# A change to a kernel

A Trainium2 kernel in raw Bass. Each change is traced through the code before it is run; then its result is given, and at the end why.

## The inputs

From the reference program:

~~~python
D_MODEL = 1024
BATCH = 1
SEQ = 256
DEPTH = 2
HEAD_DIM = 64
N_Q_HEADS = 8
N_KV_HEADS = 2
GQA_GROUP = N_Q_HEADS // N_KV_HEADS
ATTN_WIDTH = N_Q_HEADS * HEAD_DIM
KV_WIDTH = N_KV_HEADS * HEAD_DIM
N_CONV_GROUPS = 8
CONV_WIDTH = N_CONV_GROUPS * HEAD_DIM
MIX_WIDTH = ATTN_WIDTH + CONV_WIDTH
CONV_K = 3
WINDOW = 128
BLOCK = 128
D_FF = 2816
NORM_EPS = 1e-6
Q_END = ATTN_WIDTH
K_END = Q_END + KV_WIDTH
V_END = K_END + KV_WIDTH
CB_END = V_END + CONV_WIDTH
CC_END = CB_END + CONV_WIDTH
CH_END = CC_END + CONV_WIDTH
IN_WIDTH = CH_END
DEPTH_2 = 1
N_META = 16
GRID_W = 64
EPS = 1e-6
MLA_HEADS = 8
MLA_NOPE = 128
MLA_ROPE = 64
MLA_V = 128
MLA_Q_RANK = 256
MLA_KV_RANK = 256
MLA_WIDTH = MLA_HEADS * MLA_V
ROPE_BASE = 10000.0
Q_BLOCK = 128
NA_HEADS = 16
NA_HEAD_DIM = 64
NA_WIDTH = NA_HEADS * NA_HEAD_DIM
NA_WIN_R = 8
NA_WIN_C = 16
D_INNER = MLA_WIDTH + NA_WIDTH
IN_SIZES = (MLA_Q_RANK, MLA_KV_RANK, MLA_ROPE, MLA_WIDTH, NA_WIDTH, NA_WIDTH, NA_WIDTH, NA_WIDTH)
def setup_inputs(seed=0):
    out = dict(first_inputs(seed))
    for name, value in second_inputs(seed + 1).items():
        if name != "x":
            out[name + "_2"] = value
    return out
def setup_inputs(seed=0):
    import zlib
    import numpy as np
    out = dict(_drawn_inputs(seed))
    spreads = {}
    factors = {'attn_sink': 4.513,
     'norm_w_2': 6.012,
     'q_lat_norm_w_2': 8.0,
     'kv_lat_norm_w_2': 8.0,
     'mla_qn_w_2': 8.0,
     'mla_qpe_w_2': 8.0,
     'mla_kn_w_2': 8.0,
     'mla_kpe_w_2': 8.0,
     'na_q_norm_w_2': 8.0,
     'na_k_norm_w_2': 8.0,
     'na_meta_bias_2': 3.65}
    for name, (base, spread) in spreads.items():
        noise = np.random.default_rng([zlib.crc32(name.encode()), seed]).standard_normal(out[name].shape)
        drawn = base * np.exp(spread * noise) if base else spread * noise
        out[name] = jnp.asarray(drawn.astype(out[name].dtype))
    for name, factor in factors.items():
        out[name] = (out[name] * factor).astype(out[name].dtype)
    return out
~~~

## The kernel

This version passes the check below. Parts that the changes do not touch are left out, as marked.

~~~python
from contextlib import ExitStack
import numpy as np
import concourse.bass as bass
from concourse import mybir
F32 = mybir.dt.float32
F32R = mybir.dt.float32r
ACT = mybir.ActivationFunctionType
ALU = mybir.AluOpType
AX_X = mybir.AxisListType.X
P = 128
D = 1024
KT = D // P
T = 256
META = 16
TM = T + META
LAYERS = 2
FF = 2816
FT = FF // P
EPS = 1e-6
MASKED = -1e30
HEADS, HD, BLK = 8, 64, 128
QT = HEADS * HD // P
CT = 4
MH, MN, MR = 8, 128, 64
NH = 16
GW, WR, WC = 64, 4, 16
QC, KC = 32, 40
HS = TM + 48
KW = KC * WR
NW = META + KW
NK = META + T + META
EDGE = META + 16 * WR
RELR, RELC = 15, 31
SLOTS = 4
PRIME = 1
LEAD = SLOTS - 1
PT8 = 8 * P
ASIDE = {('gu1', 1): 48, ('gu1', 2): 8, ('gu2', 1): 48, ('gu2', 2): 40, ('qkv', 1): 16}
HALF = FT // 2
PTD = HALF * P
GU, DN, QKV, CONV, WOUT = 2 * FT, 2 * KT, QT + 2, 3 * CT, KT
W8_LAYER = 2 * GU + QKV + CONV + WOUT
# ... lines 43 to 46 left out
        self.pieces, self.start, self.before, self.w8, self.cols = pieces, start, before, w8, cols
# ... lines 48 to 51 left out
def plan_layer():
    phases, before, w8 = {}, [0] * SLOTS, 0
    for name, pieces, start, cols in (
        ("gu1", GU, 0, PT8), ("dn1", DN, 0, PTD), ("qkv", QKV, 0, PT8), ("conv", CONV, 0, PT8),
        ("wout", WOUT, CONV % SLOTS, PT8), ("gu2", GU, 0, PT8), ("dn2", DN, 0, PTD),
    ):
        phases[name] = Phase(pieces, start, list(before), w8, cols)
        before = [b + u for b, u in zip(before, slot_uses(pieces, start))]
# ... lines 60 to 62 left out
PHASES, LAYER_USES = plan_layer()
def tile_at(phase, i):
    return ASIDE.get((phase, i), 0)
MLA_PIECES = 2 + 1 + 2 + 2 + 2 + 2 + 1 + 8
NA_PIECES = 24
FILL = 8 + 8
FILL0 = MLA_PIECES + NA_PIECES
SECOND = FILL0 + FILL + 8
def mla_outputs():
    outs, piece = [], 0
    for kinds in ([("kv", 0)], [("kv", 1)], [("kpe", 0)], [("ql", 0)], [("ql", 1)], [("gate", 0)],
                  [("uv", t) for t in range(3)], [("kn", h) for h in range(4)], [("gate", 1)],
                  [("kn", h) for h in range(4, 8)], [("gate", 2)], [("uv", 3 + t) for t in range(3)],
                  [("qn", h) for h in range(4)], [("gate", 3)], [("qn", h) for h in range(4, 8)], [("gate", 4)],
                  [("qpe", j) for j in range(MH // 2)], [("gate", 5)], [("gate", 6)], [("gate", 7)]):
# ... lines 78 to 81 left out
    base = MLA_PIECES
    outs = [("naq", j, base + j) for j in range(8)]
    outs += [("nak", j, base + 8 + j) for j in range(8)]
    outs += [("nav", 4 * c + f, base + 16 + 4 * c + 3) for c in range(2) for f in range(4)]
    return outs
# ... lines 87 to 93 stand in the diff
G_NORM = 0
G_CONV = G_NORM + 8 * KT
G_SINK = G_CONV + LAYERS * CT * 3
G_HEAD = G_SINK + LAYERS * HEADS
HEAD_GAIN = {"kv": 0, "ql": 2, "kn": 4, "qn": 5, "kpe": 6, "qpe": 7, "naq": 8, "nak": 9}
SMALL = G_HEAD + 10
def build(nc, xT, metaT, w8, wd, small, mats, btab, rope, colmask, metabias, relbias, out):
    with ExitStack() as ctx:
# ... lines 102 to 106 left out
        raw = sb("w_raw", [P, SLOTS, PTD])
# ... lines 108 to 120 left out
        pr_all = sb("probs", [P, 4 * TM])
        PT = sb("probs_T", [P, 4, 3 * BLK])
        S, Pr = (a[:, 0:6 * BLK].rearrange("p (s c) -> p s c", s=2) for a in (s_all, pr_all))
        S4, Pr4 = (a[:].rearrange("p (s c) -> p s c", s=4) for a in (s_all, pr_all))
        Sn = s_all[:, 0:4 * NW].rearrange("p (s c) -> p s c", s=4)
        Prn = pr_all[:, 0:8 * BLK].rearrange("p (s c) -> p s c", s=4)
# ... lines 127 to 133 left out
        nm = sb("neg_max", [P, 2 * NH])
        sums = sb("row_sums", [P, 2 * NH])
# ... lines 136 to 140 left out
        ident, ones64, rot = mat[:, 0, :], mat[:, 1, :], mat[:, 2, :]
# ... lines 142 to 159 left out
            ylo = sb("y_lo", [P, 16 * T], F32R, second)
# ... lines 161 to 167 left out
            sgate = sb("silu_all", [P, 8, T], F32, second)
# ... lines 169 to 177 left out
        KEYS = (0, BLK, TM - BLK)
        latw = {"kv": (0, TM, HS), "ql": (QL0, T, T)}
        bank = [ctx.enter_context(nc.psum_tensor(f"bank{i}", [P, 512], F32)) for i in range(8)]
        SCORE, SCORES, TRANS, OUT, SUM, XSUM = 4, (4, 5), (6, 7), 1, 7, 6
# ... lines 182 to 184 left out
        w_used = [sem(f"w_used{s}") for s in range(SLOTS)]
# ... lines 186 to 206 left out
        sc_done, nm_done, sink_set = sem("sc_done"), sem("nm_done"), sem("sink_set")
        exp_done, den_done, rec_done = sem("exp_done"), sem("den_done"), sem("rec_done")
        tr_done, pt_done, pv_done = sem("tr_done"), sem("pt_done"), sem("pv_done")
        pn_done = sem("pn_done")
# ... lines 211 to 215 left out
        pj_done, pj_taken = sem("pj_done"), sem("pj_taken")
        rot_done, rt_done, rope_done = sem("rot_done"), sem("rt_done"), sem("rope_done")
        rel_loaded = [sem(f"rel_loaded{p}") for p in range(4)]
        rel_ready = sem("rel_ready")
        nav_copied, nav_turned = sem("nav_copied"), sem("nav_turned")
        silu_all = sem("silu_all_done")
        th_done = sem("th_done")
        fill_taken = sem("fill_taken")
        y_done, y_hi, y_lo = sem("y_done"), sem("y_hi_done"), sem("y_lo_done")
        res_done, stored = sem("res_done"), sem("stored")
        block = ctx.enter_context(nc.Block())
        def uses(phase, i, layer, lap=0):
            ph = PHASES[phase]
            return layer * LAYER_USES[ph.slot(i)] + lap + (ph.uses(i) + PRIME)
        def uses0(n):
            return n + PRIME
        def uses2(i):
            return LAYERS * LAYER_USES[i % SLOTS] + i // SLOTS + (1 + PRIME)
        def unit(v0, step, hh):
# ... lines 235 to 240 stand in the diff
                eng.wait_ge(w_used[piece % SLOTS], uses2(piece))
            else:
                eng.wait_ge(pj_done, mid_outputs(outs, n))
        def fill_out(m):
            return bank[6 + m % 2][:, 0:T]
# ... lines 246 to 252 stand in the diff
            at = 0 if v % 4 < 2 else NK - NW - EDGE
            return Prn[:, v % 4, at:at + NW]
        def value_tiles(b):
            return ((0, EDGE, 0), (1, P, EDGE)) if b == 0 else ((1, P, 0), (2, EDGE, P))
        C_LOADS = 16 * 6
        @block.sync
        def _(sp):
            for s in raw_full:
                sp.sem_inc(s, 16 * PRIME)
            for p in range(2):
                half = slice(p * KT // 2, (p + 1) * KT // 2)
                sp.dma_start(x[:, half, 0:T], xT[:, half]).then_inc(x_loaded[p], 16)
            def load(src, cols, slot, count):
                sp.wait_ge(lo_ready[slot], count - 1)
                sp.dma_start(raw[:, slot, 0:cols], src).then_inc(raw_full[slot], 16)
            def load_phase(name, l, ffn=None):
                ph = PHASES[name]
                def piece(i, j):
                    src = w8[l * W8_LAYER + (ph.w8 + i) + j * SLOTS] if ffn is None else \
                        wd[l * (2 * DN) + (ffn * DN + i) + j * SLOTS]
                    load(src, ph.cols, ph.slot(i), uses(name, i, l, j))
                if name == "conv":
                    for i, (jj, kind) in enumerate(CONV_ORDER):
                        load(w8[l * W8_LAYER + (ph.w8 + 3 * jj + kind)], ph.cols, ph.slot(i), uses(name, i, l))
                    return
                with sp.Fori(0, ph.pieces // SLOTS) as j:
# ... lines 279 to 282 left out
            with sp.Fori(0, LAYERS) as l:
                load_phase("gu1", l)
                load_phase("dn1", l, 0)
                load_phase("qkv", l)
                load_phase("conv", l)
# ... lines 288 to 296 stand in the diff
            sp.wait_ge(stored, 16 * KT)
        @block.gpsimd
        def _(pool):
            pool.sem_inc(y_step, PRIME)
            pool.memset(ones[:], 1.0).then_inc(const_set, 1)
            pool.memset(u[:, 0:2], 0.0).then_inc(const_set, 1)
            def add_squares(q, weighted=False):
                for k in range(KT - 1):
                    pool.wait_ge(sq_done[k % 2], q * 4 + k // 2 + 1)
                    if weighted:
                        dst = wsq if k else wacc
                        if k:
                            pool.wait_ge(wsq_step, 2 * k - 1)
                        pool.tensor_scalar(dst, sq[:, k % 2, 0:T], w6[:, k:k + 1], None, ALU.mult).then_inc(wsq_step, 1)
# ... lines 311 to 316 left out
                    if weighted and k:
                        pool.wait_ge(wsq_step, 2 * k)
                        pool.tensor_tensor(wacc, wacc, wsq, ALU.add).then_inc(wsq_step, 1)
            def final_gains():
# ... lines 321 to 323 left out
                pool.tensor_scalar(w6, w6, EPS, None, ALU.add).then_inc(fin_set, 1)
# ... lines 325 to 350 left out
            for l in range(LAYERS):
# ... lines 352 to 354 left out
                for jj in range(CT):
                    c = l * CT + jj
                    tap = [sml[:, at:at + 1] for at in range(G_CONV + 3 * c, G_CONV + 3 * c + 3)]
                    pool.wait_ge(u_done, c + (1 + PRIME))
                    if c > 1:
                        pool.wait_ge(m_done, c - 1 + PRIME)
                    yj = ya[:, jj % 2]
                    for n, at in enumerate((yj, yb[:], yc[:])):
                        pool.tensor_scalar(at, u[:, 2 - n:T + 2 - n], tap[2 - n], None, ALU.mult).then_inc(y_step, 1)
                    pool.wait_ge(y_step, c * 6 + (3 + PRIME))
                    pool.tensor_tensor(yb[:], yb[:], yc[:], ALU.add).then_inc(y_step, 1)
                    pool.wait_ge(y_step, c * 6 + (4 + PRIME))
                    pool.tensor_tensor(yj, yj, yb[:], ALU.add).then_inc(y_step, 1)
                    pool.wait_ge(y_step, c * 6 + (5 + PRIME))
# ... lines 369 to 372 left out
                if l == LAYERS - 1:
                    pool.tensor_copy(w6_last, w6[:, KT - 1:KT].broadcast_to([P, P])).then_inc(w6_set, 1)
                add_squares(3 * l + 3, l == LAYERS - 1)
            pool.wait_ge(fx_done, KT)
            pool.wait_ge(c_loaded, C_LOADS)
# ... lines 378 to 397 stand in the diff
                pool.tensor_copy(rel[:, two, at_meta:at_meta + META], metab[:, 2 * p:2 * p + 2, :])
                pool.wait_ge(rel_loaded[b], 64 * (step // 2 + 1))
                grid = raw[:, two, PT8:PT8 + T].rearrange("p h (r k) -> p h k r", r=WR)
                k0 = (GW - KC) * b
                for hh in range(2):
                    mask = cmask[:, b].unsqueeze(2).broadcast_to([P, KC, WR])
                    ins = pool.tensor_tensor(rel[:, s0 + hh, at:at + KW].rearrange("p (k r) -> p k r", r=WR),
                                             grid[:, hh, k0:k0 + KC], mask, ALU.add)
                    ins.then_inc(rel_ready, 1)
        @block.scalar
        def _(act):
            for s in (*hi_ready, *silu_done, pt_done):
                act.sem_inc(s, PRIME)
            act.dma_start(sml[:], small).then_inc(g_loaded, 16)
            def split(slot, cols, count, at=0):
                act.wait_ge(raw_full[slot], count * 16)
                act.wait_ge(w_used[slot], count - 1)
                act.activation(whi[:, slot, at:at + cols], raw[:, slot, 0:cols], ACT.Copy).then_inc(hi_ready[slot], 1)
# ... lines 416 to 422 left out
            def square(p, src):
                act.activation(sq[:, p, 0:src.shape[-1]], src, ACT.Square).then_inc(sq_done[p], 1)
# ... lines 425 to 567 left out
            def split2(piece):
                if piece < SECOND:
                    split(piece % SLOTS, PT8, uses2(piece))
            def gate_tanh(j, b):
                if 2 <= j < 8:
                    act.wait_ge(silu_all, j - 1)
                elif j >= 10:
                    act.wait_ge(fill_taken, j - 9)
                act.activation(sg[:, j % 2], b, ACT.Tanh, scale=0.5).then_inc(th_done, 1)
            def y_high(y):
                act.wait_ge(y_done, y + 1)
                act.activation(yhi[:, y * T:(y + 1) * T], g32[:, y % 2], ACT.Copy).then_inc(y_hi, 1)
            def nav_copy(outs, i):
# ... lines 581 to 584 left out
                b, dst = bank[out_bank(outs, i)], PT[:, j % 2]
# ... lines 586 to 589 left out
            def projections(outs, st):
                for n in range(len(outs) + 4):
# ... lines 592 to 604 left out
                    if g is not None and outs[st["groups"][g][0]][0] in latw:
                        for i in st["groups"][g]:
                            kind, k, _ = outs[i]
                            c = st["latent"][i]
                            act.wait_ge(pj_taken, st["n0"] + i + 1)
                            off, wid, step = latw[kind]
                            act.activation(yhi[:, off + k * step:off + k * step + wid], h32[:, c, 0:wid],
                                           ACT.Copy).then_inc(h_hi, 1)
                    i = n - LAG
                    g = st["done_at"].get(i)
                    if g is not None:
                        members = st["groups"][g]
                        kind = outs[members[0]][0]
                        m = st["normed"][members[-1]]
                        act.wait_ge(sq_used[m % 2], m // 2 + 1)
                        if g - st["g0"] >= 2:
                            act.wait_ge(pj_taken, st["n0"] + st["groups"][g - 2][-1] + 1)
# ... lines 622 to 665 stand in the diff
        def _(dve):
            for s in (*lo_ready, *gate_scaled, *up_scaled, *g_mul, *x_ready, cc_done, u_done, m_done):
                dve.sem_inc(s, PRIME)
            def split(slot, cols, count, at=0):
                dve.wait_ge(hi_ready[slot], count)
                dve.tensor_tensor(wlo[:, slot, at:at + cols], raw[:, slot, 0:cols],
                                  whi[:, slot, at:at + cols].bitcast(F32), ALU.subtract).then_inc(lo_ready[slot], 1)
            def split_ahead(name, nxt, l, i, j=0, last=True):
                ph, t = PHASES[name], i + LEAD
                if last and t >= ph.pieces:
# ... lines 676 to 881 left out
            def split2(piece):
                if piece < SECOND:
                    split(piece % SLOTS, PT8, uses2(piece))
# ... lines 885 to 890 left out
            def silu(count, j, gate, taken):
                dve.wait_ge(th_done, count + 1)
                dve.scalar_tensor_tensor(out=sgate[:, j], in0=sg[:, count % 2], scalar=1.0, in1=gate,
                                         op0=ALU.add, op1=ALU.mult).then_inc(taken, 1)
            def y_product(y, o):
                if y >= 2:
                    dve.wait_ge(y_lo, y - 1)
                dst, gate = g32[:, y % 2], sgate[:, y % 8]
                if y >= 8:
                    o = o.rearrange("p (c r) -> p r c", r=WR)
                    dst, gate = (a.rearrange("p (r c) -> p r c", r=WR) for a in (dst, gate))
                dve.scalar_tensor_tensor(out=dst, in0=o, scalar=0.5, in1=gate,
                                         op0=ALU.mult, op1=ALU.mult).then_inc(y_done, 1)
            def y_low(y):
                dve.wait_ge(y_hi, y + 1)
                dve.tensor_tensor(ylo[:, y * T:(y + 1) * T], g32[:, y % 2],
                                  yhi[:, y * T:(y + 1) * T].bitcast(F32), ALU.subtract).then_inc(y_lo, 1)
            def projections(outs, st):
                for n in range(len(outs) + LAG + 3):
# ... lines 910 to 926 left out
                    if g is not None and outs[st["groups"][g][0]][0] in latw:
                        for i in st["groups"][g]:
                            kind, k, _ = outs[i]
# ... lines 930 to 936 left out
                    if g is not None:
                        dve.wait_ge(rstd_done, 8 + g + 1)
                        for i in st["groups"][g]:
                            kind, k, _ = outs[i]
# ... lines 941 to 963 left out
                            ins.then_inc(pj_taken, 1)
                    i = n - LAG - 2
                    if 0 <= i < len(outs) and outs[i][0] == "nav":
                        j = outs[i][1]
                        dve.wait_ge(nav_turned, j + 1)
                        dve.tensor_copy(V[:, :, j * P:(j + 1) * P],
                                        bank[out_bank(outs, i)][:, 0:3 * P].rearrange("p (t c) -> p t c", t=3))\
                           .then_inc(pj_taken, 1)
                    i = n - LAG
                    if 0 <= i < len(outs):
                        kind, k, _ = outs[i]
                        if kind == "uv":
                            c, tt = divmod(k, 3)
                            wait_output(dve, outs, i)
                            v_out, v_in = V[:, tt, c * 512:(c + 1) * 512], bank[out_bank(outs, i)][:]
                            if tt < 2:
                                dve.tensor_copy(v_out, v_in).then_inc(pj_taken, 1)
                            else:
                                dve.tensor_scalar(v_out, v_in, vmask[:], None, ALU.mult).then_inc(pj_taken, 1)
                        if kind == "gate":
                            wait_output(dve, outs, i)
                            dve.tensor_copy(sgate[:, k], bank[i % 4][:, 0:T]).then_inc(pj_taken, 1)
                    for piece in pieces[1:] + late:
# ... lines 987 to 1047 stand in the diff
                dve.wait_ge(w_used[piece % SLOTS], uses2(piece))
                dve.wait_ge(fill_taken, FILL)
                dve.tensor_tensor(x[:, o, 0:T], bank[o % 4][:, 0:T], x[:, o, 0:T], ALU.add)\
                   .then_inc(res_done, 1)
        @block.tensor
        def _(pe):
            for s in w_used:
                pe.sem_inc(s, PRIME)
            def product(o, slot, t, xh, xl, first, last, n=P, at=0):
                h, lo = (w[:, slot, at + t * P:at + (t + 1) * P] for w in (whi, wlo))
# ... lines 1058 to 1062 left out
            def tile8(o, slot, n=T, at=0):
                for k in range(KT):
                    mm = product(o, slot, k, *hcols(k, n), k == 0, k == KT - 1, at=at)
                mm.then_inc(w_used[slot], 1)
            def first_pair(name, ready, q):
                for k in (*range(KT - 1), KT - 1):
                    for o in (1, 0) if k == KT - 1 else (0,):
# ... lines 1070 to 1072 left out
                        mm = product(bank[o][:, 0:T], o, k, *hcols(k), k == 0, k == KT - 1, at=tile_at(name, o))
# ... lines 1074 to 1229 left out
            def begin(piece):
                pe.wait_ge(lo_ready[piece % SLOTS], uses2(piece))
# ... lines 1232 to 1237 left out
            def run(outs, n, st_n0):
# ... lines 1239 to 1274 left out
                elif kind == "uv":
# ... lines 1276 to 1280 left out
                    for i in range(2):
# ... lines 1282 to 1285 left out
                        mm = pe.matmul(o[:], yhi[:, c:c + P], wl, start=False, stop=i == 1)
                else:
                    f = k % 4
                    def values(kp_, ft):
                        s = (piece - 3 + kp_) % SLOTS
                        b = bank[out_bank(outs, n - f + ft)][:, 0:TM]
                        for i in range(2):
                            at = i * 512 + ft * P
# ... lines 1294 to 1297 left out
                            mm = pe.matmul(b, wl, xh, start=False, stop=kp_ == 3 and i == 1)
                        return mm
                    if f == 0:
                        for kp_ in range(3):
                            begin(piece - 3 + kp_)
                            for ft in range(4):
                                if kp_ == 0 and k == 0 and ft == 3:
                                    pe.wait_ge(pj_taken, st_n0 + n - 2)
                                mm = values(kp_, ft)
# ... lines 1307 to 1310 left out
                    mm = values(3, f)
# ... lines 1312 to 1323 left out
            def projections(outs, st):
                for n in range(len(outs) + LAG + 2):
                    if n < len(outs):
                        if n >= 4:
                            pe.wait_ge(pj_taken, st["n0"] + min(n - 3, 16 if outs is NA else n))
# ... lines 1329 to 1331 left out
                    if outs is NA and n == LAG:
                        pe.wait_ge(y_done, 8)
# ... lines 1334 to 1336 left out
                    i = n - LAG - 1
                    if i in st["ropes"]:
                        c, nt = st["ropes"][i], TOKENS[outs[i][0]]
                        pe.wait_ge(pj_taken, st["n0"] + i + 1)
                        if c >= 1:
# ... lines 1342 to 1438 stand in the diff
                    mm = product(o, slot, k, yhi[:, y], ylo[:, y], k == 0, k == KT - 1)
                mm.then_inc(w_used[slot], 1)
# ... lines 1441 to 1455 stand in the diff
                if o >= 4:
                    pe.wait_ge(res_done, o - 3)
                y_tiles(bank[o % 4][:, 0:T], piece % SLOTS, 8)
def out_bank(outs, n):
    return (4, 5, 0, 1, 2, 3, 6, 7)[outs[n][1]] if outs[n][0] == "nav" else n % 4
def ends_piece(outs, n):
    return n + 1 == len(outs) or outs[n + 1][2] != outs[n][2]
def mid_outputs(outs, n):
    before = 0 if outs is MLA else sum(not ends_piece(MLA, i) for i in range(len(MLA)))
# ... lines 1465 to 1468 left out
    for n, (kind, k, piece) in enumerate(outs):
# ... lines 1470 to 1484 left out
MLA, NA = mla_outputs(), na_outputs()
# ... lines 1486 to 1535 left out
    taken = dict.fromkeys(kinds, 0)
    for n, (kind, _, _) in enumerate(MLA):
# ... lines 1538 to 1542 left out
    w8, wd = np.concatenate(pieces, 0), np.concatenate(downs, 0)
# ... lines 1544 to 1572 left out
    bias = a["na_rel_bias_2"][0].reshape(NH, -1)
    at = [((np.arange(6)[None, :, None] + 5 - half) * RELC + WC - 1 + c[None, None, :] - c[:, None, None])
          for half in range(2)]
    rel = bias[:, np.concatenate(at, 0)]
# ... lines 1577 to 1591 left out
~~~

## The check

Each version is built for the chip and then run in the instruction-level simulator with its race detector on. The run must end, and the outputs must be finite and agree with the reference within bounds. A version can fail by a data race, a semaphore race, a deadlock, NaN or inf, wrong values, a read of memory that it has not written, or a refusal by the build. The simulator fills memory that was never written with NaN and refuses most reads of bytes that still belong to an earlier tile.

## Change 1, to the kernel above

~~~diff
--- before.py
+++ after.py
@@ -87,7 +87,7 @@
 CONV_ORDER = [(0, 0), (0, 1), (0, 2), (1, 0), (1, 1), (1, 2), (2, 0), (2, 1), (3, 0), (3, 1), (2, 2), (3, 2)]
 MIX_ORDER = [0, QT, 1, QT + 1, 2, 3, QT + 2, QT + 3]
 LAG = 1
-EARLY = (5, 3)
+EARLY = 7
 WARM = 16
 NORM_WIDTH = {"kv": 256, "kpe": 64, "ql": 256, "kn": 128, "qn": 128, "qpe": 64, "naq": 64, "nak": 64}
 TOKENS = {"kv": TM, "kpe": TM, "ql": T, "kn": TM, "qn": T, "qpe": T, "naq": T, "nak": TM, "gate": T}
@@ -235,6 +235,8 @@
             return v0 + 2 * step + hh
         U0 = LAYERS * HEADS
         STEPS0 = LAYERS * QT
+        NA0 = U0 + 2 * MH
+        PAIRS = NH // 2
         def wait_output(eng, outs, n):
             piece = outs[n][2]
             if ends_piece(outs, n):
@@ -246,7 +248,8 @@
         def conv_bank(jj, kind):
             return bank[2 if (jj, kind) == (CT - 2, 2) else (2, 3, 0)[kind]][:, 0:T]
         def score_bank(step, hh, mla):
-            return bank[2 * (step % 2) + hh][:, 0:TM] if mla else bank[hh][:, 0:NW]
+            at = step % 2 * NW
+            return bank[2 * (step % 2) + hh][:, 0:TM] if mla else bank[hh][:, at:at + NW]
         def key_window(b):
             return slice(0, NW) if b == 0 else slice(NK - NW, NK)
         def probs_window(v):
@@ -288,9 +291,26 @@
                 load_phase("wout", l)
                 load_phase("gu2", l)
                 load_phase("dn2", l, 1)
-            with sp.Fori(0, SECOND // SLOTS) as j:
+            def load2(piece):
+                load(w8[LAYERS * W8_LAYER + piece], PT8, piece % SLOTS, uses2(piece))
+            def load_bias(step):
+                p, b, s0 = step // 2, step % 2, 2 * (step % 2)
+                if step >= 2:
+                    sp.wait_ge(rel_ready, 2 * (step - 1))
+                for r in range(WR):
+                    t, c = r // 2, r % 2 * GW + QC * b
+                    src = relbias[2 * p:2 * p + 2, c:c + QC, 2 - 2 * t:6 - 2 * t, :].rearrange("h c r k -> c h (r k)")
+                    sp.dma_start(raw[r::WR, s0:s0 + 2, PT8:PT8 + T], src).then_inc(rel_loaded[b], 16)
+            with sp.Fori(0, FILL0 // SLOTS) as j:
                 for r in range(SLOTS):
                     load(w8[(LAYERS * W8_LAYER + r) + j * SLOTS], PT8, r, uses2(r) + j)
+            load_bias(0)
+            load_bias(1)
+            for piece in range(FILL0, SECOND):
+                load2(piece)
+                step = piece - FILL0 - LEAD
+                if 2 <= step < NH:
+                    load_bias(step)
             for o in range(KT):
                 sp.wait_ge(res_done, o + 1)
                 sp.dma_start(out[o], x[:, o, 0:T]).then_inc(stored, 16)
@@ -378,20 +398,9 @@
             pool.wait_ge(tr_done, U0 + 2 * MH)
             pool.memset(Prn[:, 0:2, NW:EDGE + P], 0.0)
             pool.memset(Prn[:, 2:4, 0:NK - NW - EDGE], 0.0)
-            def load_bias(step):
-                p, b, s0 = step // 2, step % 2, 2 * (step % 2)
-                if step >= 2:
-                    pool.wait_ge(rel_ready, 2 * (step - 1))
-                for r in range(WR):
-                    t, c = r // 2, r % 2 * GW + QC * b
-                    src = relbias[2 * p:2 * p + 2, c:c + QC, 2 - 2 * t:6 - 2 * t, :].rearrange("h c r k -> c h (r k)")
-                    pool.dma_start(raw[r::WR, s0:s0 + 2, PT8:PT8 + T], src).then_inc(rel_loaded[b], 16)
-            load_bias(0)
             for step in range(NH):
                 p, b, s0 = step // 2, step % 2, 2 * (step % 2)
                 two = slice(s0, s0 + 2)
-                if step + 1 < NH:
-                    load_bias(step + 1)
                 if step >= 2:
                     pool.wait_ge(nm_done, U0 + 2 * MH + 2 * (step - 1))
                 at_meta, at = (0, META) if b == 0 else (KW, 0)
@@ -622,44 +631,55 @@
                         rstd(bank[6 + g % 2][:, 0:TOKENS[kind]], g % 2, NORM_WIDTH[kind], TOKENS[kind], 8 + g + 1)
                     for piece in pieces[1:] + late:
                         split2(piece + LEAD)
-            def probs_T(v0, step, cols):
-                for hh in range(2):
-                    v = unit(v0, step, hh)
-                    act.wait_ge(tr_done, U0 + v + 1)
-                    act.activation(PT[:, v % 4, 0:cols], bank[4 + hh][:, 0:cols], ACT.Copy).then_inc(pt_done, 1)
-            def attention(v0, steps, mla):
-                for i in range(steps + 3):
-                    if not mla and 2 <= i < steps + 2:
-                        probs_T(v0, i - 2, 2 * BLK)
-                    if i < steps:
+            def exps(v, src, dst, scale):
+                act.wait_ge(nm_done, U0 + v + 1)
+                act.activation(dst, src, ACT.Exp, bias=nm[:, v % 32:v % 32 + 1], scale=scale,
+                               accum_out=sums[:, v % 32:v % 32 + 1]).then_inc(exp_done, 1)
+            def mla_attention():
+                for i in range(MH + 3):
+                    if i < MH:
                         for hh in range(2):
-                            v = unit(v0, i, hh)
-                            act.wait_ge(nm_done, U0 + v + 1)
-                            src = score_bank(i, hh, True) if mla else Sn[:, v % 4]
-                            dst = Pr4[:, v % 4] if mla else probs_window(v)
-                            act.activation(dst, src, ACT.Exp, bias=nm[:, v % 32:v % 32 + 1],
-                                           scale=1.0 if mla else -1.0, accum_out=sums[:, v % 32:v % 32 + 1])\
-                               .then_inc(exp_done, 1)
-                    if mla and i < steps:
+                            v = unit(0, i, hh)
+                            exps(v, score_bank(i, hh, True), Pr4[:, v % 4], 1.0)
                         gate_tanh(i, sgate[:, i])
-                    if mla and 1 <= i <= steps:
-                        probs_T(v0, i - 1, 3 * BLK)
-                    if not mla and i < FILL:
-                        split2(FILL0 + i + LEAD)
-                    if not mla and i < 8:
-                        act.wait_ge(w_used[(FILL0 + i) % SLOTS], uses2(FILL0 + i))
-                        gate_tanh(8 + i, fill_out(i))
+                    if 1 <= i <= MH:
+                        for hh in range(2):
+                            v = unit(0, i - 1, hh)
+                            act.wait_ge(tr_done, U0 + v + 1)
+                            act.activation(PT[:, v % 4], bank[4 + hh][:, 0:3 * BLK], ACT.Copy).then_inc(pt_done, 1)
                     p = (i - 3) // 2
                     if i >= 3 and i % 2:
-                        for y in (2 * p, 2 * p + 1) if mla else (8 + p,):
+                        for y in (2 * p, 2 * p + 1):
                             y_high(y)
+            def pair_gate(m):
+                if m < 8:
+                    act.wait_ge(w_used[(FILL0 + m) % SLOTS], uses2(FILL0 + m))
+                    gate_tanh(8 + m, fill_out(m))
+            def pair_probs_T(p):
+                for hh in range(2):
+                    act.wait_ge(tr_done, NA0 + 2 * p + hh + 1)
+                    act.activation(PT[:, hh::2, 0:2 * BLK], bank[4 + hh][:].rearrange("p (t c) -> p t c", t=2),
+                                   ACT.Copy).then_inc(pt_done, 1)
+            def na_attention():
+                for p in range(PAIRS):
+                    if p >= 1:
+                        pair_gate(2 * p - 1)
+                    split2(FILL0 + 2 * p + LEAD)
+                    for v in range(2 * MH + 4 * p, 2 * MH + 4 * p + 4):
+                        exps(v, Sn[:, v % 4], probs_window(v), -1.0)
+                    if p >= 1:
+                        y_high(8 + p - 1)
+                    pair_gate(2 * p)
+                    split2(FILL0 + 2 * p + 1 + LEAD)
+                    pair_probs_T(p)
+                y_high(8 + PAIRS - 1)
             projections(MLA, ST_MLA)
             act.preload_act_table_set("exp_and_others")
-            attention(0, MH, True)
+            mla_attention()
             act.preload_act_table_set("natural_log_exp_and_others")
             projections(NA, ST_NA)
             act.preload_act_table_set("exp_and_others")
-            attention(2 * MH, NH, False)
+            na_attention()
             for piece in range(FILL0 + FILL, SECOND):
                 split2(piece + LEAD)
         @block.vector
@@ -987,61 +1007,74 @@
                         split2(piece + LEAD)
                     if outs is MLA and 8 <= n < 8 + KT:
                         final_x(n - 8)
-            def neg_max(v0, step, mla):
-                for hh in range(2):
-                    v = unit(v0, step, hh)
-                    c, scores = v % 32, score_bank(step, hh, mla)
-                    dve.wait_ge(sc_done, U0 + v + 1)
-                    if mla:
-                        dve.tensor_reduce(nm[:, c:c + 1], scores, AX_X, ALU.max, negate=True).then_inc(nm_done, 1)
-                    else:
-                        i = v - v0
-                        dve.wait_ge(rel_ready, i + 1)
-                        dve.tensor_tensor_reduce(Sn[:, v % 4], scores, rel[:, i % 4], -1.0, 3.0e38, ALU.add, ALU.min,
-                                                 nm[:, c:c + 1]).then_inc(nm_done, 1)
-            def normalise(v0, step, mla):
-                v = unit(v0, step, 0)
+            def normalise(v, probs):
                 c = v % 32
                 dve.wait_ge(exp_done, U0 + v + 2)
                 dve.reciprocal(rec[:, c:c + 2], sums[:, c:c + 2]).then_inc(rec_done, 1)
                 dve.wait_ge(rec_done, STEPS0 + v // 2 + 1)
                 for hh in range(2):
-                    pr = Pr4[:, (v + hh) % 4] if mla else probs_window(v + hh)
+                    pr = probs(v + hh)
                     dve.tensor_scalar(pr, pr, rec[:, c + hh:c + hh + 1], None, ALU.mult).then_inc(pn_done, 1)
-            def attention(v0, steps, mla):
-                for i in range(steps + 3):
-                    if 1 <= i <= steps:
-                        normalise(v0, i - 1, mla)
-                    if i < steps:
-                        neg_max(v0, i, mla)
-                    if mla and i < steps:
+            def mla_attention():
+                for i in range(MH + 3):
+                    if 1 <= i <= MH:
+                        normalise(unit(0, i - 1, 0), lambda v: Pr4[:, v % 4])
+                    if i < MH:
+                        for hh in range(2):
+                            c = unit(0, i, hh)
+                            dve.wait_ge(sc_done, U0 + c + 1)
+                            dve.tensor_reduce(nm[:, c:c + 1], score_bank(i, hh, True), AX_X, ALU.max, negate=True)\
+                               .then_inc(nm_done, 1)
                         silu(i, i, sgate[:, i], silu_all)
-                    if not mla and 1 <= i <= FILL:
-                        split2(FILL0 + i - 1 + LEAD)
-                    m = i - 1
-                    if not mla and 0 <= m < 8:
-                        silu(8 + m, m, fill_out(m), fill_taken)
-                    elif not mla and 8 <= m < FILL:
-                        piece, o = FILL0 + m, m - 8
-                        dve.wait_ge(w_used[piece % SLOTS], uses2(piece))
-                        dve.tensor_tensor(x[:, o, 0:T], fill_out(m), x[:, o, 0:T], ALU.add).then_inc(fill_taken, 1)
                     if i >= 4 and i % 2 == 0:
-                        p = (i - 4) // 2
-                        for y in (2 * p, 2 * p + 1) if mla else (8 + p,):
+                        for y in (i - 4, i - 3):
                             y_low(y)
                     if i >= 3 and i % 2:
                         p = (i - 3) // 2
-                        if mla:
-                            dve.wait_ge(pv_done, U0 + unit(v0, i - 2, 1) + 1)
-                            for hh in range(2):
-                                y_product(2 * p + hh, bank[6 + p % 2][:, hh * T:(hh + 1) * T])
-                        else:
-                            dve.wait_ge(pv_done, U0 + unit(v0, i - 2, 1) + 1)
-                            y_product(8 + p, bank[2 + p % 2][:, 0:T])
+                        dve.wait_ge(pv_done, U0 + unit(0, i - 2, 1) + 1)
+                        for hh in range(2):
+                            y_product(2 * p + hh, bank[6 + p % 2][:, hh * T:(hh + 1) * T])
+            def pair_neg_max(p):
+                for t in range(2):
+                    for hh in range(2):
+                        i = 4 * p + 2 * t + hh
+                        c = (2 * MH + i) % 32
+                        if t == 0:
+                            dve.wait_ge(sc_done, NA0 + 4 * p + 3 + hh)
+                        dve.wait_ge(rel_ready, i + 1)
+                        dve.tensor_tensor_reduce(Sn[:, i % 4], score_bank(t, hh, False), rel[:, i % 4], -1.0, 3.0e38,
+                                                 ALU.add, ALU.min, nm[:, c:c + 1]).then_inc(nm_done, 1)
+            def taken(m):
+                piece = FILL0 + m
+                if m < 8:
+                    silu(8 + m, m, fill_out(m), fill_taken)
+                else:
+                    dve.wait_ge(w_used[piece % SLOTS], uses2(piece))
+                    dve.tensor_tensor(x[:, m - 8, 0:T], fill_out(m), x[:, m - 8, 0:T], ALU.add).then_inc(fill_taken, 1)
+            def pair_output(p):
+                dve.wait_ge(pv_done, NA0 + 4 * p + 4)
+                y_product(8 + p, bank[2 + p % 2][:, 0:T])
+            def na_attention():
+                for p in range(PAIRS):
+                    if p >= 1:
+                        taken(2 * p - 1)
+                    pair_neg_max(p)
+                    if p >= 1:
+                        pair_output(p - 1)
+                    split2(FILL0 + 2 * p + LEAD)
+                    for t in range(2):
+                        normalise(unit(2 * MH, 2 * p + t, 0), probs_window)
+                    taken(2 * p)
+                    if p >= 1:
+                        y_low(8 + p - 1)
+                    split2(FILL0 + 2 * p + 1 + LEAD)
+                taken(FILL - 1)
+                pair_output(PAIRS - 1)
+                y_low(8 + PAIRS - 1)
             projections(MLA, ST_MLA)
-            attention(0, MH, True)
+            mla_attention()
             projections(NA, ST_NA)
-            attention(2 * MH, NH, False)
+            na_attention()
             for o in range(8):
                 piece = FILL0 + FILL + o
                 split2(piece + LEAD)
@@ -1342,97 +1375,112 @@
                             pe.wait_ge(rt_done, c)
                         pe.matmul(bank[SCORE][:, 0:nt], rot, S[:, c % 2, 0:nt], start=True, stop=True)\
                           .then_inc(rot_done, 1)
-            def scores(v0, step, mla):
+            def mla_scores(step):
                 p, tok = step // 2, slice(step % 2 * P, (step % 2 + 1) * P)
                 for hh in range(2):
-                    v, o = unit(v0, step, hh), score_bank(step, hh, mla)
-                    if mla:
-                        if step >= 2:
-                            pe.wait_ge(exp_done, U0 + v - 3)
-                        pe.matmul(o, qn[:, 2 * p + hh, tok], kn[:, 2 * p + hh, :], start=True, stop=False)
-                    else:
-                        if step >= 1:
-                            pe.wait_ge(nm_done, U0 + v - 1)
-                        r = slice(hh * HD, (hh + 1) * HD)
-                        pe.matmul(o, qn[r, p, tok], kna[r, p, key_window(step % 2)], start=True, stop=True)\
-                          .then_inc(sc_done, 1)
-                for hh in range(2) if mla else ():
-                    r, o = slice(hh * MR, (hh + 1) * MR), score_bank(step, hh, True)
-                    pe.matmul(o, qp[r, p, tok], kp[r, :], start=False, stop=True).then_inc(sc_done, 1)
-            def transposes(v0, step, mla):
+                    if step >= 2:
+                        pe.wait_ge(exp_done, U0 + unit(0, step, hh) - 3)
+                    pe.matmul(score_bank(step, hh, True), qn[:, 2 * p + hh, tok], kn[:, 2 * p + hh, :], start=True, stop=False)
                 for hh in range(2):
-                    v = unit(v0, step, hh)
+                    r = slice(hh * MR, (hh + 1) * MR)
+                    pe.matmul(score_bank(step, hh, True), qp[r, p, tok], kp[r, :], start=False, stop=True).then_inc(sc_done, 1)
+            def mla_transposes(step):
+                for hh in range(2):
+                    v = unit(0, step, hh)
                     pe.wait_ge(pn_done, U0 + v + 1)
                     if step >= 1:
                         pe.wait_ge(pt_done, U0 + v - 1 + PRIME)
-                    for n, c in enumerate(KEYS if mla else (0, EDGE if step % 2 == 0 else P)):
-                        src = Pr4[:, v % 4, c:c + BLK] if mla else Prn[:, v % 4, c:c + BLK]
-                        tr = pe.transpose(bank[4 + hh][:, n * BLK:(n + 1) * BLK], src, ident)
+                    for n, c in enumerate(KEYS):
+                        tr = pe.transpose(bank[4 + hh][:, n * BLK:(n + 1) * BLK], Pr4[:, v % 4, c:c + BLK], ident)
                     tr.then_inc(tr_done, 1)
-            def values_of(v0, step, mla):
+            def mla_values(step):
                 p, t = step // 2, step % 2
                 if t == 0 and p >= 2:
-                    pe.wait_ge(y_done, 2 * p - 2 if mla else 8 + p - 1)
-                def value(n, hh):
-                    v, h = unit(v0, step, hh), 2 * p + hh
-                    if mla:
-                        at, rows, tile, last = hh * T + t * P, P, n, n == 2
-                        o, w = bank[6 + p % 2][:, at:at + P], V[:, tile, h * P:(h + 1) * P]
+                    pe.wait_ge(y_done, 2 * p - 2)
+                for hh in range(2):
+                    v, h, at = unit(0, step, hh), 2 * p + hh, hh * T + t * P
+                    pe.wait_ge(pt_done, U0 + v + (1 + PRIME))
+                    for n in range(3):
+                        mm = pe.matmul(bank[6 + p % 2][:, at:at + P], V[:, n, h * P:(h + 1) * P],
+                                       PT[:, v % 4, n * BLK:(n + 1) * BLK], start=n == 0, stop=n == 2)
+                    mm.then_inc(pv_done, 1)
+            def mla_attention():
+                for i in range(MH + 2):
+                    if i < MH:
+                        mla_scores(i)
+                    if i >= 2:
+                        mla_values(i - 2)
+                    if 1 <= i <= MH:
+                        mla_transposes(i - 1)
+            def pair_scores(p):
+                for t in range(2):
+                    for hh in range(2):
+                        if t == 0 and p >= 1:
+                            pe.wait_ge(nm_done, NA0 + 4 * p - 1 + hh)
+                        r = slice(hh * HD, (hh + 1) * HD)
+                        pe.matmul(score_bank(t, hh, False), qn[r, p, t * P:(t + 1) * P], kna[r, p, key_window(t)],
+                                  start=True, stop=True).then_inc(sc_done, 1)
+            def pair_transposes(p):
+                for hh in range(2):
+                    pe.wait_ge(pn_done, NA0 + 4 * p + 3 + hh)
+                    for t in range(2):
+                        for n, c in enumerate((0, P if t else EDGE)):
+                            at = (2 * t + n) * BLK
+                            tr = pe.transpose(bank[4 + hh][:, at:at + BLK], Prn[:, 2 * t + hh, c:c + BLK], ident)
+                    tr.then_inc(tr_done, 1)
+            def pair_values(p):
+                if p >= 2:
+                    pe.wait_ge(y_done, 8 + p - 1)
+                pe.wait_ge(pt_done, NA0 + 2 * p + (2 + PRIME))
+                if p == 0:
+                    pe.wait_ge(pj_taken, len(MLA) + len(NA))
+                for t in range(2):
+                    for n, (tile, rows, _) in enumerate(value_tiles(t)):
+                        for hh in range(2):
+                            h = 2 * p + hh
+                            mm = pe.matmul(bank[2 + p % 2][hh * HD:(hh + 1) * HD, t * P:(t + 1) * P],
+                                           V[0:rows, tile, h * HD:(h + 1) * HD],
+                                           PT[0:rows, 2 * t + hh, n * BLK:(n + 1) * BLK], start=n == 0, stop=n == 1)
+                            if n == 1:
+                                mm.then_inc(pv_done, 1)
+            def fill(m, ks):
+                piece = FILL0 + m
+                if ks[0] == 0:
+                    begin(piece)
+                    if m >= 2:
+                        pe.wait_ge(fill_taken, m - 1)
                     else:
-                        tile, rows, _ = value_tiles(t)[n]
-                        last = n == 1
-                        o = bank[2 + p % 2][hh * HD:(hh + 1) * HD, t * P:(t + 1) * P]
-                        w = V[0:rows, tile, h * HD:(h + 1) * HD]
-                    mm = pe.matmul(o, w, PT[0:rows, v % 4, n * BLK:(n + 1) * BLK], start=n == 0, stop=last)
-                    if last:
-                        mm.then_inc(pv_done, 1)
-                if mla:
-                    for hh in range(2):
-                        pe.wait_ge(pt_done, U0 + unit(v0, step, hh) + (1 + PRIME))
-                        for n in range(3):
-                            value(n, hh)
-                else:
-                    pe.wait_ge(pt_done, U0 + unit(v0, step, 1) + (1 + PRIME))
-                    if step == 0:
-                        pe.wait_ge(pj_taken, len(MLA) + len(NA))
-                    for n in range(2):
-                        for hh in range(2):
-                            value(n, hh)
-            def fill(m):
-                piece = FILL0 + m
-                begin(piece)
-                if m >= 2:
-                    pe.wait_ge(fill_taken, m - 1)
-                else:
-                    pe.wait_ge(pj_taken, len(MLA) + 23 + m)
-                if m == 8:
-                    pe.wait_ge(y_lo, 8)
-                for k in range(KT):
+                        pe.wait_ge(pj_taken, len(MLA) + 23 + m)
+                    if m == 8:
+                        pe.wait_ge(y_lo, 8)
+                for k in ks:
                     xh, xl = hcols(k) if m < 8 else (yhi[:, k * T:(k + 1) * T], ylo[:, k * T:(k + 1) * T])
                     mm = product(fill_out(m), piece % SLOTS, k, xh, xl, k == 0, k == KT - 1)
-                mm.then_inc(w_used[piece % SLOTS], 1)
+                if ks[-1] == KT - 1:
+                    mm.then_inc(w_used[piece % SLOTS], 1)
             def last_pair(o, k):
                 slot, y = (FILL0 + FILL + o) % SLOTS, slice((8 + k) * T, (9 + k) * T)
                 if k == 0:
                     begin(FILL0 + FILL + o)
-                    pe.wait_ge(nm_done, U0 + 2 * MH + 2 * NH)
+                    pe.wait_ge(nm_done, NA0 + 2 * NH)
                 pe.wait_ge(y_lo, 8 + k + 1)
                 mm = product(bank[o][:, 0:T], slot, k, yhi[:, y], ylo[:, y], k == 0, k == KT - 1)
                 if k == KT - 1:
                     mm.then_inc(w_used[slot], 1)
-            def attention(v0, steps, mla):
-                for i in range(steps + 2):
-                    if i < steps:
-                        scores(v0, i, mla)
-                        if not mla:
-                            fill(i)
-                    elif not mla:
-                        for k in range(EARLY[i - steps]):
-                            last_pair(i - steps, k)
-                    if i >= 2:
-                        values_of(v0, i - 2, mla)
-                    if 1 <= i <= steps:
-                        transposes(v0, i - 1, mla)
+            def na_attention():
+                for p in range(PAIRS):
+                    pair_scores(p)
+                    if p >= 1:
+                        pair_values(p - 1)
+                    fill(2 * p, range(KT))
+                    fill(2 * p + 1, range(KT // 2))
+                    pair_transposes(p)
+                    fill(2 * p + 1, range(KT // 2, KT))
+                for k in range(EARLY):
+                    last_pair(0, k)
+                pair_values(PAIRS - 1)
+                for k in range(EARLY):
+                    last_pair(1, k)
             def y_tiles(o, slot, y0):
                 for k in range(KT):
                     y = slice((y0 + k) * T, (y0 + k + 1) * T)
@@ -1441,15 +1489,13 @@
             projections(MLA, ST_MLA)
             pe.wait_ge(rope_done, 1 + MH // 2)
             pe.wait_ge(pj_taken, len(MLA))
-            attention(0, MH, True)
+            mla_attention()
             projections(NA, ST_NA)
             pe.wait_ge(pj_taken, len(MLA) + 20)
-            attention(2 * MH, NH, False)
-            pe.wait_ge(fill_taken, FILL)
-            for k in range(KT):
+            na_attention()
+            for k in range(EARLY, KT):
                 for o in range(2):
-                    if k >= EARLY[o]:
-                        last_pair(o, k)
+                    last_pair(o, k)
             for o in range(2, 8):
                 piece = FILL0 + FILL + o
                 begin(piece)
~~~

### Trace

1. The hunks in order.
 - `EARLY = 7` replaces a pair.
 - `NA0`, `PAIRS` are new counts.
 - `score_bank` puts two steps side by side in banks 0 and 1.
 - `load_bias` moves from the Pool queue to SP, among the piece loads (`raw` tail, `rel_loaded`, `rel_ready`).
 - Pool loses its loads.
 - ACT attention splits into an MLA and a pair form (`PT`, `Prn`, `pt_done`, `th_done`).
 - DVE does the same (`Sn`, `nm`, `sgate`, `g32`, `fill_taken`).
 - PE does the same (banks 0 to 7, `sc_done`, `tr_done`, `pv_done`) and loses `pe.wait_ge(fill_taken, FILL)`.

2. Constants: U0=16, NA0=32, PAIRS=8, NW=176, NK=288, EDGE=80, FILL0=20+24=44, FILL=16, SECOND=68. `Fori(0, FILL0 // SLOTS)` makes 11 trips and covers 44 pieces; the Python loop covers 44 to 67. No piece is lost.

3. Bias loads. They write `raw` columns 1024 to 1279 of 1408. The dn2 pieces used those columns, but each slot's first MLA load waits on `lo_ready`, so their splits are done. Reuse waits `rel_ready` 2(step-1), which Pool reaches after adding step-2. `rel_loaded[b]` is shared by step and step+2, and that same wait follows the earlier Pool wait. Closed.

4. Can SP deadlock? `load_bias(2p+1)` follows the load of piece 44+2p+4, which waits for the split of piece 44+2p, done at the end of pair p-2. It also waits `rel_ready` 4p; Pool's step 2p-1 needs `nm_done` 32+4(p-1), from pair p-2. For p=1 and p=7 everything awaited lies in an earlier pair. Closed.

5. Scores. 2*176=352 columns fit a bank. Each matmul is a whole group, so the second `start=True` clears only bits, as the Trainium skill's PSUM page says. DVE waits `sc_done` 32+4p+3+hh: count 3 is t1 hh0, so bank 0 is complete; 4 completes bank 1. PE returns to them after `nm_done` 32+4p-1+hh, that is, 4(p-1)+3 and 4(p-1)+4, when both windows have been read. At p=0 `pj_taken` +20 covers the nav outputs in banks 4, 5, 0 and 1. Closed.

6. Transposes. `pn_done` 32+4p+3+hh covers t0 and t1 of that head. Banks 4 and 5 are rewritten with no direct `pt_done` wait; is ACT still copying? `pair_values(p-1)` stands before on PE and waits `pt_done` 32+2p+PRIME, all copies of p-1. For p=0 the MLA values waited likewise. `PT[:, hh::2, 0:256]` receives columns (2t+n)*128, which is what the value matmuls read. ACT overwrites it after `tr_done` 32+2p+hh+1, issued behind the previous values; matmuls complete in order. Closed.

7. Values. `pv_done` gains four a pair, and DVE waits 32+4p+4. Bank 2+p%2 is reused after `y_done` 8+p-1, which includes the output of p-2. At p=0 all 24 NA outputs are awaited. Closed.

8. Softmax buffers. `Sn` is rewritten in pair p after both normalises of p-1 waited `exp_done`. `Prn` is rewritten by ACT after `pair_probs_T(p-1)` waited both `tr_done` counts. `nm`, `sums` and `rec` columns run 16..31, 0..15 consistently. `rec_done` 8+v//2+1 matches one increment per normalise. Closed.

9. Fills and queue order. `fill(2p+1)` waits `fill_taken` 2p, given by `taken(2p-1)` at the start of pair p, after `fill(2p-1)`. DVE's `pair_output(p-1)` needs PE values that stand before `fill(2p)`. ACT's `y_high(8+p-1)` follows `exps`, whose maxima DVE emits first. At the end, `last_pair(0, k)` for k<7 needs `y_lo` up to 15, given in pair 7 without values(7). Pieces 60 and 61 are split in pairs 6 and 7. No cycle.

10. Same-engine hazards on DVE. `y_product` reads `gate = sgate[:, y % 8]`, written by `silu(8 + m, m, ...)` on the same engine. The Trainium skill's VectorE page states that the DRAIN does not make a same-engine read-after-write safe without a semaphore, though one intervening op hid it in the measured case. The kernel orders such pairs explicitly: `dve.wait_ge(fill_taken, FILL)` before the final `x` add, and `dve.wait_ge(y_lo, y - 1)` before `g32` is rewritten. Which wait orders `sgate` in the new sequence?

11. The old sequence: `y_product(8)` came at i=3, after `silu(10, 2)`. That waited `th_done` 11, and `gate_tanh(10)` had `act.wait_ge(fill_taken, j - 9)` = 1, so silu 0 was known complete. In MLA the chain through `silu_all` is similar: silu(3) implies silus 0 and 1.

12. The new sequence at p=1: `pair_output(0)` reads `sgate[:, 0]`, written by `taken(0)` in pair 0, which raises `fill_taken` to 1. The DVE waits in between:
 - split of piece 48 waits `hi_ready`; ACT there waits `raw_full` and `w_used`.
 - `taken(1)` waits `th_done` 10; `gate_tanh(9)` takes neither branch, since `2 <= j < 8` and `j >= 10` are both false.
 - `pair_neg_max(1)` waits `sc_done` and `rel_ready`, which depend on `nm_done` from pair 0, before `taken(0)`.
 - `pair_output(0)` waits `pv_done` 36; PE reaches it through `pt_done` and `pj_taken`, while its first `fill_taken` wait, in `fill(2)`, comes after `pair_values(0)`.
 - `y_product(8)` waits `y_lo` 7, an MLA count.
 None implies `fill_taken` 1.

13. Could a later DVE increment stand in for it? Between the two accesses DVE raises `lo_ready`, `fill_taken` 2 and `nm_done`. ACT's exps of pair 1 observe the last, but `pair_output(0)` does not wait on them. So nothing printed orders the write of `sgate[:, 0]` before the read.

14. Other trips: for p=2, `taken(3)` waits `th_done` 12, and `gate_tanh(11)` waited `fill_taken` 2, so silu 1 is ordered. Later trips are likely ordered through such waits too. Only the first pair has the hole. The removed PE wait on `fill_taken` is covered at the final `x` add by DVE's own wait, which the change leaves as it was.

15. Forecast: counts, banks and queue order hold, and in practice several instructions lie between the two accesses, so values would likely be right. A detector that wants a semaphore for same-engine dependencies, as the kernel's own waits suggest, reports `sgate[:, 0]` as unordered in the first pair on every schedule. The remaining doubt is whether it counts DVE queue order as ordering. The likeliest first failure is a data race.

Verdict before the run: it fails with a data race (chance of passing: 36 in 100).

### Result

The version failed with a data race.

~~~text
RaceCondition: Single-core race (core 0)
READ(silu_all) without proper synchronization with prior op WRITE(silu_all) which is DVE instruction #1234, but this READ is only synchronized with DVE instructions through #1233.
Prior Instruction I-4364 : DVE TensorScalarPtr wait:S[th_done]>=9 out=[dt.float32@silu_all_set:[[2048, 128], [1, 256]]] in=[dt.float32@silu_gate_set:[[512, 128], [1, 256]], 1, dt.float32@bank6_set:[[512, 128], [1, 256]]] op0=AluOpType.add reverse0=False op1=AluOpType.mult reverse1=False apply_transpose=False is_tensor_scalar_addr=False is_scalar_tensor_tensor=True is_tensor_tensor_scan=False negate_second_output=False  update:S[fill_taken]++1
Current Instruction I-4381 : DVE TensorScalarPtr wait:S[y_lo_done]>=7 out=[dt.float32@gated_32_set:[[512, 128], [1, 256]]] in=[dt.float32@bank2_set:[[512, 128], [1, 4], [4, 64]], 0.5, dt.float32@silu_all_set:[[2048, 128], [1, 256]]] op0=AluOpType.mult reverse0=False op1=AluOpType.mult reverse1=False apply_transpose=False is_tensor_scalar_addr=False is_scalar_tensor_tensor=True is_tensor_tensor_scan=False negate_second_output=False  update:S[y_done]++1
~~~

## Trying a fix

Step 12 names it: DVE #1234 is `silu(8, 0, ...)`, which waits `th_done` 9 and raises `fill_taken`; the read is `y_product(8)`, whose printed wait is `y_lo` 7. `pair_output(p)` must wait for `fill_taken` p + 1, the write of `sgate[:, p]`.

~~~diff
--- before.py
+++ after.py
@@ -1054,4 +1054,5 @@
             def pair_output(p):
                 dve.wait_ge(pv_done, NA0 + 4 * p + 4)
+                dve.wait_ge(fill_taken, p + 1)
                 y_product(8 + p, bank[2 + p % 2][:, 0:T])
             def na_attention():
~~~

`taken(m)` is the m+1st increment of `fill_taken`, so p + 1 covers exactly the write that `pair_output(p)` reads. DVE has issued 2p + 2 such increments by then, so the wait cannot deadlock; the uncounted ones follow in DVE order, as at PE's existing wait in `fill`. The risk left is a later fault that this first report hid; the recounted banks, buffers and semaphores show none. Chance of passing: 85 in 100.

The patched version passed the check.

The run confirms that the added wait removes the reported race and that no second fault appeared; the patched version was not run on a chip. It cures the fault: the read now waits for the writer's own increment. Only p = 0 needed it: step 14 finds p = 1 ordered through `th_done`, which also orders p = 2 to 5, and for p = 6 and 7 `fill(8)` and `fill(9)` waited `fill_taken` 7 and 8 before they raised the `w_used` that `taken` awaits. Nothing of the change is given up. A wait for `fill_taken` 1 before `gate_tanh(9)` would likely do too, untested.

## Why change 1 failed

The rule is the message's: DVE queue order alone does not order a read after an earlier write, so a wait or an explicit drain must show the writer complete. Before the change, the detour through ACT in step 11 gave that.

On a chip, the VectorE page measured that one intervening DVE op removes such a hazard. Six stand between here (one split, one silu, four reduces), so likely only the checker objects; not run.

The trace in hindsight. The forecast was right. Steps 11 to 13 decided it: they name the pair in the message and find no wait that orders it. Step 14's count for p=2 also holds.

The doubt left in step 15, "whether it counts DVE queue order as ordering", is settled: it does not.

To carry over. When a rewrite moves a VectorE read nearer to an earlier VectorE write of the same buffer, or takes out a wait between them, trace the waits between them back through the other engines. Check that they reach the writer's own increment, or that of a later compute instruction of the same engine, and not only that of the instruction before it.
